# A change to a kernel

A Trainium2 kernel in raw Bass. Each change is traced through the code before it is run; then its result is given, and at the end why.

## The inputs

From the reference program:

~~~python
D_MODEL = 1024
BATCH = 1
SEQ = 256
DEPTH = 2
GRID_W = 64
CTX_LEN = 256
N_MIXERS = 3
N_MOD = 9
FFN_HIDDEN = 256 * ((8 * D_MODEL + 767) // 768)
FFN_RESIDUAL = 0.5
DN_HEAD_DIM = 128
DN_HEADS = D_MODEL // DN_HEAD_DIM
DN_CONV = 5
DN_CHUNK = 64
SWA_HEAD_DIM = 64
SWA_HEADS = D_MODEL // SWA_HEAD_DIM
SWA_KV_HEADS = SWA_HEADS // 4
WINDOW = 128
ATTN_BLOCK = 128
RET_HEADS = 4
RET_QK_DIM = D_MODEL // RET_HEADS
RET_V_DIM = 2 * RET_QK_DIM
RET_CHUNK = 128
ROPE_BASE = 10000.0
EPS = 1e-6
DEPTH_2 = 1
MEM_LEN = 256
NEG_INF = -1e30
CONV_DIM = D_MODEL
CONV_KERNEL = 31
SSD_INNER = 2 * D_MODEL
SSD_HEAD_DIM = 64
SSD_HEADS = SSD_INNER // SSD_HEAD_DIM
SSD_GROUPS = 4
SSD_STATE = 128
SSD_CONV = 4
SSD_CHUNK = 128
SSD_XBC = SSD_INNER + 2 * SSD_GROUPS * SSD_STATE
ATTN_HEADS = 16
ATTN_KV_HEADS = 4
ATTN_HEAD_DIM = 64
ATTN_DIM = ATTN_HEADS * ATTN_HEAD_DIM
ATTN_KV_DIM = ATTN_KV_HEADS * ATTN_HEAD_DIM
ATTN_WINDOW = 128
REL_BUCKETS = 32
REL_MAX_DIST = 128
XATTN_HEADS = 4
def setup_inputs(seed=0):
    out = dict(first_inputs(seed))
    for name, value in second_inputs(seed + 1).items():
        if name != "x":
            out[name + "_2"] = value
    return out
def setup_inputs(seed=0):
    import zlib
    import numpy as np
    out = dict(_drawn_inputs(seed))
    spreads = {}
    factors = {'norm_g': 5.744,
     'dn_o_gain': 8.0,
     'swa_q_gain': 8.0,
     'swa_k_gain': 8.0,
     'swa_sink': 8.0,
     'rel_table_2': 28.777,
     'norm_mix_2': 4.604,
     'gate_bias_2': 31.88,
     'conv_dw_b_2': 31.827,
     'conv_ln_g_2': 39.525,
     'conv_ln_b_2': 184.73,
     'ssd_conv_b_2': 32.759,
     'ssd_D_2': 200.0,
     'ssd_norm_g_2': 30.564,
     'attn_q_norm_2': 8.0,
     'attn_k_norm_2': 8.0,
     'attn_sinks_2': 200.0,
     'norm_xattn_2': 8.0,
     'norm_mem_2': 8.0,
     'xattn_q_norm_2': 8.0,
     'xattn_k_norm_2': 8.0,
     'norm_mlp_2': 14.176}
    for name, (base, spread) in spreads.items():
        noise = np.random.default_rng([zlib.crc32(name.encode()), seed]).standard_normal(out[name].shape)
        drawn = base * np.exp(spread * noise) if base else spread * noise
        out[name] = __import__('jax').numpy.asarray(drawn.astype(out[name].dtype))
    for name, factor in factors.items():
        out[name] = (out[name] * factor).astype(out[name].dtype)
    return out
~~~

## The kernel

This version passes the check below. Parts that the changes do not touch are left out, as marked.

~~~python
from contextlib import ExitStack
import concourse.bass as bass
from concourse import mybir
F32 = mybir.dt.float32
F32R = mybir.dt.float32r
ACT = mybir.ActivationFunctionType
ALU = mybir.AluOpType
AX_X = mybir.AxisListType.X
P = 128
D = 1024
KT = D // P
CTX, LAT = 256, 256
TOK = CTX + LAT
FFN = 2816
FT = FFN // P
EPS = 1e-6
BANK = 512
UNIT = 8
# ... lines 19 to 21 left out
CHUNKS = TOK // P
BLK, SMALL = 32, 5
# ... lines 24 to 30 left out
    def mark(self, *names):
        self.count += 1
        for name in names:
            assert self.steps.setdefault(name, self.count) == self.count, f"two steps are called {name}"
        return self.sem, 1
    def after(self, *name):
        if name not in self.steps:
            assert not self.counted, f"nothing makes {name}"
            return self.sem, 1
        return self.sem, self.steps[name]
class Feed:
    def __init__(self, plan):
        self.base, self.source = {}, []
# ... lines 44 to 47 left out
    def unit(self, stream, tile):
        return self.base[stream] + tile // UNIT
# ... lines 50 to 75 left out
        self.PE, self.AC, self.DV, self.PO = (
            Progress(sem(name), steps.setdefault(name, {}), counted)
            for name in ("pe_done", "act_done", "dve_done", "pool_done"))
# ... lines 79 to 85 left out
        self.X = f("residual", KT, TOK)
        self.W = f("weights_landing", LANDS, 1024)
        self.WH, self.WL = (f(n, SLOTS, 1024, dtype=F32R) for n in ("weights_hi", "weights_lo"))
        self.B = [ctx.enter_context(nc.psum_tensor(f"bank{b}", [P, BANK], F32)) for b in range(4)]
        self.upper = ctx.enter_context(nc.psum_tensor("upper_banks", [P, 4 * BANK], F32))
        self.B += [self.upper[:, b * BANK:(b + 1) * BANK] for b in range(4)]
        self.C = {}
# ... lines 93 to 101 left out
        self.mod, self.scale, self.gate = f("mod", 288), f("scale", 2, 3, 16), f("gate", 2, 3, 16)
        self.rms, self.rr = f("rms", 96), f("rr", 96)
        self.region = -(-nc.sbuf_base // 32) * 32
        self.region_end = nc.sbuf_top
        self.F = Feed([(n, dram[n]) for n in STREAMS])
# ... lines 107 to 112 left out
        at = self.at
        r = lambda name, kb, *shape: at(name, int(kb * KB), *shape, dtype=F32R)
        f = lambda name, kb, *shape: at(name, int(kb * KB), *shape)
        self.n_hi, self.n_lo = r("normed_hi", 0, KT, TOK), r("normed_lo", 16, KT, TOK)
        self.work = f("norm_work", 32, KT, TOK)
        self.hid_hi, self.hid_lo = r("hidden_hi", 32, FT, TOK), r("hidden_lo", 76, FT, TOK)
        self.sqs = f("square_sums", 133, TOK)
        self.sil, self.sq = f("silus", 120, 2, TOK), f("squares", 120, 2, TOK)
# ... lines 121 to 128 left out
        self.o_hi, self.o_lo = r("dn_o_hi", 32, KT, TOK), r("dn_o_lo", 48, KT, TOK)
# ... lines 130 to 140 left out
        self.vnew, self.vnd, self.S = ([f(f"dn_{n}{d}", 120 + m + .5 * d, P) for d in range(2)] for m, n in enumerate(("vnew", "vnd", "state")))
        self.osq, self.ostat = f("dn_osq", 124, TOK), f("dn_ostat", 123, 32)
        self.rope, self.window = f("rope", 124, 2, LAT), f("window", 126, 2, TOK)
# ... lines 144 to 162 left out
        self.cme, self.st = f("ssd_cme", 10, 3, 2, P), f("ssd_st", 15, 2, P)
# ... lines 164 to 173 left out
        self.relu, self.square = f("relus", 88, 4, LAT), f("relu_squares", 92, 4, LAT)
def feed_act(k, act, limit):
    F = k.F
    while F.hi_made < limit:
        u = F.hi_made
        act.wait_ge(k.landed[u % LANDS], 16 * (u // LANDS + 1))
        if u >= SLOTS:
            act.wait_ge(*k.PE.after("unit used", u - SLOTS))
        k.nc.scalar.activation(k.WH[:, u % SLOTS, :], k.W[:, u % LANDS, :], ACT.Copy).then_inc(*k.AC.mark(("unit hi", u)))
        F.hi_made += 1
def feed_pool(k, pool, limit):
    F = k.F
# ... lines 186 to 191 left out
def three(nc, out, lhs, rhs, start, stop):
    (lh, ll), (rh, rl) = lhs, rhs
    nc.tensor.matmul(out, ll, rh, start=start, stop=False, skip_group_check=True)
    nc.tensor.matmul(out, lh, rl, start=False, stop=False, skip_group_check=True)
    return nc.tensor.matmul(out, lh, rh, start=False, stop=stop, skip_group_check=True)
def tile_parts(k, pe, stream, tile, width=P):
    per = 1024 // width
    u, at = k.F.base[stream] + tile // per, tile % per * width
    if at == 0:
        pe.wait_ge(*k.PO.after("unit lo", u))
    return k.WH[:, u % SLOTS, at:at + width], k.WL[:, u % SLOTS, at:at + width]
def linear(k, pe, st, stream, n_tiles, depth, x, tokens, freed, ready=None, first=1, beside=None, banks=4):
# ... lines 204 to 207 left out
        mm = three(nc, k.B[n % banks][:, 0:tokens], w, x(d), d == 0, d == depth - 1)
# ... lines 209 to 215 left out
    def begin(n):
        if freed(n) is not None:
            pe.wait_ge(*freed(n))
    for n in range(first):
        begin(n)
    for d in range(depth):
        if ready is not None and ready(d) is not None:
            pe.wait_ge(*ready(d))
# ... lines 224 to 228 left out
    for n in range(first, n_tiles):
        begin(n)
        for d in range(depth):
# ... lines 232 to 237 stand in the diff
    nc = k.nc
    pe.wait_ge(k.ada_landed[u], 16)
    if u >= 4 and u % 4 == 0:
# ... lines 241 to 246 left out
    mm.then_inc(*k.PE.mark(("ada acc", u)))
# ... lines 248 to 255 left out
        mm = nc.tensor.matmul(k.B[7][:, 8 * m:8 * m + 8], k.pieces[:, m * P:(m + 1) * P], k.C["sel"], start=True, stop=True)
# ... lines 257 to 269 left out
    at = slice(4 * u - 12, 4 * u + 4)
# ... lines 271 to 298 left out
    first = a if p == 0 else min(rows_until(st, p - 2) + ROW_LANDS - 1 if p >= 2 else a + ROW_LANDS - 1, b)
# ... lines 300 to 320 left out
    tokens = src.shape[-1]
# ... lines 322 to 326 left out
def stat_pe(k, pe, st, d, tokens, bank=4):
    pe.wait_ge(*k.AC.after(st, "sq", d))
    for c in range(tokens // P):
        mm = k.nc.tensor.matmul(ck(k.B[bank], c), k.sq[:, d % 2, c * P:(c + 1) * P], k.C["ones"],
                                start=d == 0 and c == 0, stop=d == KT - 1, skip_group_check=True)
    mm.then_inc(*k.PE.mark((st, "stat", d)))
def busy_pe(k, n, bank=6):
    for _ in range(n):
        k.nc.tensor.matmul(k.B[bank][:, 0:256], k.C["ident"], k.C["cond_pack"][:, 0:256], start=True, stop=True)
def sums_pe(k, pe, st, tokens):
    for last, src in ((0, k.sqs), (1, k.sq[:, (KT - 1) % 2])):
        pe.wait_ge(*(k.AC.after(st, "sq", KT - 1) if last else k.DV.after(st, "sum", KT - 2)))
        for c in range(tokens // P):
            mm = k.nc.tensor.matmul(ck(k.B[4], c), ck(src, c), k.C["ones"],
                                    start=not last and c == 0, stop=last == 1, skip_group_check=True)
        if not last and st not in QUIET:
# ... lines 343 to 345 left out
    tokens = src.shape[-1]
# ... lines 347 to 351 left out
def sums_dve(k, dve, st, d, tokens):
    dve.wait_ge(*k.AC.after(st, "sq", d))
    if d >= 2:
        dve.wait_ge(*k.DV.after(st, "sum", d - 1))
    s = k.sqs[:, 0:tokens]
    k.nc.vector.tensor_tensor(s, s, k.sq[:, d % 2, 0:tokens], ALU.add).then_inc(*k.DV.mark((st, "sum", d)))
def rms_act(k, act, st, tokens, bank=4):
    act.wait_ge(*k.PE.after(st, "stat", KT - 1))
    n = tokens // P
    sums = k.B[bank][:].rearrange("p (c t) -> p c t", t=P)[:, 0:n, 0]
    k.nc.scalar.activation(k.rms[:, 0:n], sums, ACT.Sqrt, scale=1.0 / D, bias=k.C["eps"]).then_inc(*k.AC.mark((st, "rms")))
QUIET = ("norm00", "norm xattn")
def spread_pe(k, pe, st, tokens, bank=5):
    if st not in QUIET:
        busy_pe(k, 1)
    pe.wait_ge(*k.DV.after(st, "r"))
    for c in range(tokens // P):
        mm = k.nc.tensor.transpose(k.B[bank][:, c * P:(c + 1) * P], k.rr[:, c:c + 1].to_broadcast([P, P]), k.C["ident"])
    mm.then_inc(*k.PE.mark((st, "spread")))
    if st not in QUIET:
        busy_pe(k, BUSY[tokens])
BUSY = {TOK: 7, LAT: 4}
def norm_act(k, act, st, work, hi, parts):
    for d in range(KT):
        for n, (a, b, scale, shift) in enumerate(parts):
            act.wait_ge(*k.DV.after(st, "scaled", d, n))
            k.nc.scalar.activation(hi(d)[:, a:b], work(d)[:, a:b], ACT.Identity,
                                   bias=shift(d) if shift else 0.0).then_inc(*k.AC.mark((st, "hi", d, n)))
# ... lines 380 to 383 left out
def norm_scaled_dve(k, dve, st, d, src, work, parts, bank=5):
    if d == 0:
        dve.wait_ge(*k.PE.after(st, "spread"))
    for n, (a, b, scale, shift) in enumerate(parts):
# ... lines 388 to 390 left out
    for n, (a, b, scale, shift) in enumerate(parts):
# ... lines 392 to 399 left out
        if d and st in MODULATED:
            norm_low_dve(k, dve, st, d - 1, work, hi, lo, parts)
MODULATED = ("norm00", "norm01", "norm02", "norm10", "norm11", "norm12")
def norm_ready(k, st):
    return lambda d: (k.DV if st in MODULATED else k.PO).after(st, "lo", d)
def norm_pool(k, pool, st, work, hi, lo):
    if st in MODULATED:
        pool.wait_ge(*k.DV.after(st, "lo", KT - 1))
        return
    for d in range(KT):
        pool.wait_ge(*k.AC.after(st, "hi", d, 0))
        k.nc.gpsimd.tensor_tensor(lo(d), work(d), hi(d).bitcast(F32), ALU.subtract).then_inc(*k.PO.mark((st, "lo", d)))
def modulated(k, l, n, first=0):
    col = lambda c: lambda d: k.scale[:, l, n, 2 * d + c:2 * d + c + 1]
    shift = lambda c: lambda d: k.mod[:, ((l * 9 + n * 3) * KT + d) * 2 + c:((l * 9 + n * 3) * KT + d) * 2 + c + 1]
    return [(a - first, b - first, col(c), shift(c)) for c, (a, b) in enumerate(((0, CTX), (CTX, TOK))) if b > first]
def gated(k, l, n):
# ... lines 417 to 427 stand in the diff
        p = n // 2
        feed_act(k, act, k.F.ahead(stream, max(n + 1, 2) * KT))
        if n % 2 == 0:
            act.wait_ge(*k.PE.after(st, "acc", n))
# ... lines 432 to 434 left out
        else:
            act.wait_ge(*k.DV.after(st, "raw", p))
            nc.scalar.activation(hi(p), k.sil[:, p % 2, 0:tokens], ACT.Copy).then_inc(*k.AC.mark((st, "hi", p)))
# ... lines 438 to 447 left out
        nc.vector.tensor_tensor(lo(p), s, hi(p).bitcast(F32), ALU.subtract).then_inc(*k.DV.mark((st, "lo", p)))
        if st in ROWS:
# ... lines 450 to 452 left out
def down_freed(k, up, st):
    def freed(n):
        if n >= 4:
            return k.DV.after(st, "ev", n - 4)
        return k.DV.after(up, "raw", FT - 2 + n // 2) if n % 2 else k.AC.after(up, "silu", FT - 2 + n // 2)
    return freed
def down_ready(k, up):
    return lambda d: k.DV.after(up, "lo", max(d, FT - 3)) if d in (0, FT - 2, FT - 1) else None
def out_pe(k, pe, st, stream, depth, x, tokens, freed, ready, stat=None, first=1, beside=None, late=False):
    def after(n):
        if beside is not None:
            beside(n)
    linear(k, pe, st, stream, KT, depth, x, tokens, freed, ready, first=first, beside=after)
# ... lines 466 to 479 stand in the diff
        if gate is None:
            x = k.X[:, n, first:TOK]
            nc.vector.tensor_tensor(x, x, k.B[n % 4][:, 0:tokens], ALU.add).then_inc(*k.DV.mark((st, "ev", n)))
        else:
            for c, (a, b) in enumerate(((0, CTX), (CTX, TOK))):
                if b > first:
# ... lines 486 to 491 stand in the diff
flat = lambda t: t.rearrange("p a b -> p (a b)")
ck = lambda t, c: t[:, c * P:(c + 1) * P]
# ... lines 494 to 497 left out
def delta_pe(k, pe):
    nc, st = k.nc, "dn"
    def freed(n):
        if n < 4:
            return None
        m = n - 4
        return k.AC.after(st, "abt") if m == 0 else k.DV.after(st, "conv", m - 1) if m <= QKV else k.AC.after(st, "z", m - 1 - QKV)
    def beside(n):
        g = (n - 6) // 4
        if n >= 6 and n % 4 == 2 and g < 4:
            pe.wait_ge(*k.AC.after(st, "sq", 4 * g + 3))
            if g:
                pe.wait_ge(*k.AC.after(st, "norms", g - 1))
            for j in range(4):
                mm = nc.tensor.matmul(k.B[4][block(j), :], k.C["ones"][:, 0:BLK], k.sq4[:, j, :], start=True, stop=True)
            mm.then_inc(*k.PE.mark((st, "stat", g)))
        if n == 2:
            pe.wait_ge(*k.AC.after(st, "abt"))
            for c in range(CHUNKS):
                mm = nc.tensor.transpose(k.B[5][:, c * 32:(c + 1) * 32], k.abt[0:32, c * P:(c + 1) * P], k.C["ident"][0:32, 0:32])
            mm.then_inc(*k.PE.mark((st, "ab")))
        if n == 5:
            pe.wait_ge(*k.DV.after(st, "g"))
            for d in range(2):
                g = k.dg["g"][:].rearrange("p (c d h) -> p c d h", d=2, h=8)[:, :, d, :]
                nc.tensor.matmul(k.B[5][:, 128 + d * 32:160 + d * 32], k.C["until"][:, d, :], g, start=True, stop=True)
                mm = nc.tensor.matmul(k.B[5][:, 192 + d * 32:224 + d * 32], k.C["ones"], g, start=True, stop=True)
            mm.then_inc(*k.PE.mark((st, "sums")))
        g = n - QKV - 4
        if 0 <= g < 4:
            pe.wait_ge(*k.DV.after(st, "r", g))
            if g:
                pe.wait_ge(*k.DV.after(st, "normed", 4 * g - 1))
            for j in range(4):
# ... lines 532 to 539 stand in the diff
    ab = B[5][:, 0:128].rearrange("p (x w h) -> p x w h", w=2, h=8)
    for n in range(DN_TILES):
        feed_act(k, act, k.F.ahead("w_dn", max(n + 1, 2) * KT))
        if n == 0:
            act.wait_ge(*k.PE.after(st, "acc", 0))
            nc.scalar.activation(k.abt[0:32, :], B[0][0:32, :], ACT.Copy).then_inc(*k.AC.mark((st, "abt")))
# ... lines 546 to 578 left out
def short_conv(k, dve, st, name, n, bank, y, seqs, length, taps, mid, before):
    nc = k.nc
    tokens, width = seqs * length, taps.shape[1]
# ... lines 582 to 586 left out
    last = (st, "tap", n, mid)
# ... lines 588 to 592 left out
        last = (st, name, n) if j == others[-1] else (st, "tap", n, j)
# ... lines 594 to 596 left out
    nc, st = k.nc, "dn"
    B, dg, tmp, C = k.B, k.dg, k.ab_tmp, k.C
# ... lines 599 to 636 left out
        mm = k.nc.tensor.matmul(ck(bank, c), lhs[:, c, :], rhs[:, c, :], start=True, stop=True)
# ... lines 638 to 653 left out
        mm = k.nc.tensor.matmul(bank[to, c * 64:c * 64 + 64], lhs(c), rhs(c), start=True, stop=True)
# ... lines 655 to 657 left out
        mm = k.nc.tensor.transpose(ck(bank, c), src(c), k.C["ident"])
# ... lines 659 to 675 left out
    for bank, rhs, name, d in ((k.B[6], kh, "kk", 0), (k.B[7], qh, "kq", 1)):
# ... lines 677 to 721 left out
        mm = nc.tensor.matmul(ck(k.B[2 + d], c), k.Y[d][:, c, :], k.vtok[i % 2][:, c, :], start=c == 0, stop=True,
                              skip_group_check=True)
# ... lines 724 to 754 left out
        mm = k.nc.tensor.matmul(k.B[5][:, 256 + 64 * c:320 + 64 * c], ck(k.osq, c), k.C["ones"][:, 0:64], start=True, stop=True)
# ... lines 756 to 765 left out
        levels, after = i < DN_HEADS, i + 1 < DN_HEADS
# ... lines 767 to 798 left out
    ident = k.level[:, 2 * SMALL, :].unsqueeze(1).to_broadcast([P, CHUNKS, BLK])
# ... lines 800 to 807 left out
            nc.gpsimd.tensor_copy(ad[block(b)], k.at_[p][d][block(b), :, block(b)]).then_inc(*k.PO.mark(("head", i, "ad", d, b)))
# ... lines 809 to 812 left out
        nc.gpsimd.tensor_tensor(y[:], ad[:], level_mask(k, d, 0), ALU.mult).then_inc(*k.PO.mark(("head", i, "ym", d)))
        pool.wait_ge(*k.PO.after("head", i, "ym", d))
        nc.gpsimd.tensor_tensor(y[:], ident, y[:], ALU.subtract).then_inc(*k.PO.mark(("head", i, "y0", d)))
# ... lines 816 to 819 left out
        nc.gpsimd.tensor_tensor(k.lm[d][:, s - 1], k.ad[d][:], level_mask(k, d, s), ALU.mult).then_inc(*k.PO.mark(("head", i, "lm", s, d)))
# ... lines 821 to 876 left out
    def root(i, n):
        act.wait_ge(*k.DV.after("head", i, "ostat"))
        at = slice(4 * (i + 1 - n), 4 * (i + 1))
        nc.scalar.activation(k.rms[:, at], k.ostat[:, at], ACT.Sqrt, scale=1.0 / P, bias=k.C["eps"]).then_inc(*k.AC.mark(("head", i, "rms")))
# ... lines 881 to 1057 left out
def heads_end_dve(k, dve):
# ... lines 1059 to 1063 left out
    for i in range(DN_HEADS):
        z = k.z[:, i, :]
        dve.wait_ge(*k.PE.after("head", i, "spread"))
        nc.vector.tensor_tensor(z, z, k.B[4 + i % 4][:], ALU.mult).then_inc(*k.DV.mark(("head", i, "out")))
def heads_end_pool(k, pool):
    for i in range(DN_HEADS):
        pool.wait_ge(*k.AC.after("head", i, "o hi"))
        k.nc.gpsimd.tensor_tensor(k.o_lo[:, i, :], k.z[:, i, :], k.o_hi[:, i, :].bitcast(F32),
                                  ALU.subtract).then_inc(*k.PO.mark(("head", i, "o lo")))
HEAD = 64
Q_HEADS = [h for pair in range(2) for i in range(4) for h in (8 * pair + i, 8 * pair + 4 + i)]
class Window:
    def __init__(self, k, st, q, keys, v, o, sc, pt, cols, n_tokens, first, blocks, gains, sink, streams, source):
        self.st, self.q, self.keys, self.v, (self.o_hi, self.o_lo) = st, q, keys, v, o
        self.sc, self.pt, self.cols = sc, pt, cols
# ... lines 1079 to 1084 stand in the diff
    pe.wait_ge(*k.AC.after(st, name + " sq", n))
    for c in range(chunks):
        mm = k.nc.tensor.matmul(k.B[bank][:, at + 2 * c:at + 2 * c + 2], k.sq[:, n % 2, c * P:(c + 1) * P], sel,
                                start=True, stop=True)
    mm.then_inc(*k.PE.mark((st, name + " stat", n)))
def small_spread_pe(k, pe, st, name, n, chunks, bank, col, to):
    pe.wait_ge(*k.DV.after(st, name + " r", n))
    for c in range(chunks):
        for hh in range(2):
# ... lines 1094 to 1100 stand in the diff
    def key_norm(n):
        small_stat_pe(k, pe, st, "k", n, kt, sel, 4, 8 * n)
    def key_spread(n):
# ... lines 1104 to 1120 stand in the diff
        pe.wait_ge(*k.DV.after(st, "k normed", n))
        if n:
            pe.wait_ge(*k.DV.after(st, "k roped", n - 1))
# ... lines 1124 to 1130 left out
    def beside(n):
        if n < 2:
            key_spread(n)
        if w.rope and 1 <= n < 3:
            if n == 1:
                pe.wait_ge(*k.AC.after(st, "v", kt - 1))
            turn(n - 1)
        if n >= 1:
            small_stat_pe(k, pe, st, "q", n - 1, qt, sel, 4, 16 + 4 * (n - 1))
        if n >= 2:
            q_spread(n - 2)
        if w.rope and n >= 3:
            q_turn(n - 3)
        if w.rope and n == 5:
            pe.wait_ge(*k.DV.after(st, "k roped", 1))
            band_pe(k, pe)
# ... lines 1147 to 1161 left out
def window_project_act(k, act, w):
    nc, st = k.nc, w.st
    kt, qt = w.n_tokens // P, LAT // P
    def square(name, n, tile):
        tokens = tile.shape[-1]
        if name == "k" or n >= 2:
            if name == "q" or n >= 2:
                act.wait_ge(*k.PE.after(st, name + " stat", n - 2))
        else:
            act.wait_ge(*k.PE.after(st, "k stat", n))
        act.wait_ge(*k.AC.after(*((st, "k", n) if name == "k" else (st + " q", "ev", n))))
        nc.scalar.activation(k.sq[:, n % 2, 0:tokens], tile, ACT.Square).then_inc(*k.AC.mark((st, name + " sq", n)))
    def root(name, n, at, width):
        act.wait_ge(*k.PE.after(st, name + " stat", 1 if name == "k" else n))
        scale, eps = (1.0 / HEAD, "eps") if name == "k" else (1.0, "eps_width")
        nc.scalar.activation(k.rms[:, at:at + width], k.B[4][:, at:at + width], ACT.Sqrt, scale=scale,
                             bias=k.C[eps]).then_inc(*k.AC.mark((st, name + " rms", n)))
    feed_act(k, act, k.F.ahead(w.streams[0], 2 * KT))
    for n in range(2):
        act.wait_ge(*k.PE.after(st + " k", "acc", n))
        nc.scalar.activation(w.keys[:, n, :], k.B[n][:, 0:w.n_tokens], ACT.Copy).then_inc(*k.AC.mark((st, "k", n)))
        square("k", n, w.keys[:, n, :])
    feed_act(k, act, k.F.ahead(w.streams[1], 2 * KT))
    for n in range(2):
# ... lines 1186 to 1192 stand in the diff
        nc.scalar.activation(w.q[:, n, :], k.B[n % 4][:, 0:LAT], ACT.Copy).then_inc(*k.AC.mark((st + " q", "ev", n)))
        square("q", n, w.q[:, n, :])
        if n:
# ... lines 1196 to 1199 left out
def window_project_dve(k, dve, w, fill=lambda n: None):
    nc, st, C = k.nc, w.st, k.C
    kt, qt = w.n_tokens // P, LAT // P
    def inverse(name, n, at, width):
        dve.wait_ge(*k.AC.after(st, name + " rms", n))
        nc.vector.reciprocal(k.rr[:, at:at + width], k.rms[:, at:at + width]).then_inc(*k.DV.mark((st, name + " r", n)))
    def scaled(name, n, tile, gain):
        dve.wait_ge(*k.PE.after(st, name + " spread", n))
        nc.vector.scalar_tensor_tensor(tile, tile, gain, k.B[5][:, 0:tile.shape[-1]], ALU.mult, ALU.mult).then_inc(*k.DV.mark((st, name + " normed", n)))
# ... lines 1209 to 1709 left out
    def square(j):
        act.wait_ge(*k.PO.after("ssd", "y2", j))
        if j >= 2:
            act.wait_ge(*k.PE.after("ssd", "stat", j - 2))
        nc.scalar.activation(k.sq[:, j % 2, 0:LAT], k.z2[:, j, :], ACT.Square).then_inc(*k.AC.mark(("ssd", "sq", j)))
# ... lines 1715 to 1830 left out
    def low(t):
        dve.wait_ge(*k.AC.after("ssd", "y hi", t))
        nc.vector.tensor_tensor(k.y_lo[:, t, :], k.xbc[:, t, :], k.y_hi[:, t, :].bitcast(F32), ALU.subtract).then_inc(*k.DV.mark(("ssd", "y lo", t)))
# ... lines 1834 to 2045 left out
def mlp2_pe(k, pe):
    freed = lambda n: k.DV.after("up2", "square", n - 8) if n >= 8 else None
# ... lines 2048 to 2051 left out
def mlp2_act(k, act):
    nc = k.nc
    def high(n):
        act.wait_ge(*k.DV.after("up2", "square", n))
        nc.scalar.activation(k.mh_hi[:, n, :], k.square[:, n % 4, :], ACT.Copy).then_inc(*k.AC.mark(("up2", "hi", n)))
# ... lines 2057 to 2066 left out
def mlp2_dve(k, dve):
    nc = k.nc
    def low(n):
        dve.wait_ge(*k.AC.after("up2", "hi", n))
        nc.vector.tensor_tensor(k.mh_lo[:, n, :], k.square[:, n % 4, :], k.mh_hi[:, n, :].bitcast(F32), ALU.subtract).then_inc(*k.DV.mark(("up2", "lo", n)))
# ... lines 2072 to 2080 left out
MLPS = {"mlp00": ("norm00", "up00", "down00", 0, 0, TOK, "norm01"),
# ... lines 2082 to 2084 left out
def first_norm(k, tokens):
    a = TOK - tokens
    return (lambda d: k.X[:, d, a:TOK], lambda d: k.work[:, d, 0:tokens], lambda d: k.n_hi[:, d, a:TOK], lambda d: k.n_lo[:, d, a:TOK])
# ... lines 2088 to 2091 left out
        return (lambda p: k.hid_hi[:, p, :], lambda p: k.hid_lo[:, p, :])
    return (lambda p: k.hid1_hi[:, p, :], lambda p: k.hid1_lo[:, p, :])
def mlp_pe(k, pe, st):
# ... lines 2095 to 2102 stand in the diff
    out_act(k, act, st + " down", "w_" + down, FT, tokens, stat=after)
def mlp_dve(k, dve, st):
    norm, up, down, l, n, tokens, after = MLPS[st]
# ... lines 2106 to 2108 left out
def mlp_pool(k, pool, st, between=None):
    norm, up, down, l, n, tokens, after = MLPS[st]
# ... lines 2111 to 2139 left out
def start_dve(k, dve):
    src, work, hi, lo = first_norm(k, TOK)
# ... lines 2142 to 2148 left out
    dve.wait_ge(*k.DV.after("ada scale", 0, 0))
    for d in range(KT):
        norm_scaled_dve(k, dve, "norm00", d, src, work, modulated(k, 0, 0))
        if d:
            norm_low_dve(k, dve, "norm00", d - 1, work, hi, lo, modulated(k, 0, 0))
    norm_low_dve(k, dve, "norm00", KT - 1, work, hi, lo, modulated(k, 0, 0))
def pe_program(k, pe):
# ... lines 2156 to 2174 stand in the diff
           lambda d: k.DV.after("swa", "o lo", d), stat="norm12", first=4)
    spread_pe(k, pe, "norm12", LAT)
    mlp_pe(k, pe, "mlp11")
# ... lines 2178 to 2196 left out
def norm_of_act(k, act, st, tokens, where, parts):
    src, work, hi, lo = where
    rms_act(k, act, st, tokens)
    norm_act(k, act, st, work, hi, parts)
def act_program(k, act):
    swa, attn = windows(k)
# ... lines 2203 to 2218 stand in the diff
    norm_of_act(k, act, "norm12", LAT, first_norm(k, LAT), modulated(k, 1, 2, CTX))
    mlp_act(k, act, "mlp11")
    norm_of_act(k, act, "norm mix", LAT, second_norm(k), gains_of(k, "norm_mix"))
# ... lines 2222 to 2237 left out
def norm_of_dve(k, dve, st, tokens, where, parts):
    src, work, hi, lo = where
    norm_dve(k, dve, st, src, work, hi, lo, tokens, parts)
def dve_program(k, dve):
# ... lines 2242 to 2258 stand in the diff
    norm_of_dve(k, dve, "norm12", LAT, first_norm(k, LAT), modulated(k, 1, 2, CTX))
    mlp_dve(k, dve, "mlp11")
    norm_of_dve(k, dve, "norm mix", LAT, second_norm(k), gains_of(k, "norm_mix"))
# ... lines 2262 to 2280 left out
def pool_program(k, pool):
    norm = lambda st, where: norm_pool(k, pool, st, *where[1:])
    first, lat, second = first_norm(k, TOK), first_norm(k, LAT), second_norm(k)
# ... lines 2284 to 2299 stand in the diff
    out_pool(k, pool, "w_swa_out", KT)
    norm("norm12", lat)
    mlp_pool(k, pool, "mlp11")
# ... lines 2303 to 2316 left out
def sp_program(k, sp, out):
    F, dram = k.F, k.dram
    def load(u):
        if u >= LANDS:
            sp.wait_ge(*k.PO.after("unit lo", u - LANDS))
        sp.dma_start(k.W[:, u % LANDS, :], F.source[u]).then_inc(k.landed[u % LANDS], 16)
    def level():
        sp.wait_ge(*k.DV.after("ada mod", ROWS["mlp00"][1] // KT - 1))
        sp.dma_start(k.level[:], dram["late_level"]).then_inc(k.level_landed, 16)
    def rope():
        sp.wait_ge(*k.DV.after("ada mod", ROWS["mlp10"][1] // KT - 1))
# ... lines 2328 to 2334 stand in the diff
        sp.wait_ge(*k.PE.after("attn out", "acc", KT - 1))
        sp.dma_start(k.mem[:], dram["late_mem"]).then_inc(k.mem_landed, 16)
    skew = k.nc.dram_tensor(f"skew{int(k.counted)}", [P, 16, 384], F32, kind="Internal").ap()
    late = {F.base["w_dn"] + 27: level, F.base["w_down10"] + 10: rope, F.base["w_swa_q"]: rel,
            F.base["w_swa_out"] + 4: lambda: band_rows_sp(k, sp, skew),
            F.base["w_swa_out"] + 6: lambda: band_shift_sp(k, sp, skew), F.base["w_conv_out"] + 6: mem}
    sp.dma_start(k.C["cond_pack"][:], dram["cond_pack"]).then_inc(k.cond_landed, 16)
    for u in range(2):
        ada_dma(k, sp, u)
    sp.dma_start(k.X[:], dram["tokens"]).then_inc(k.tokens_landed, 16)
# ... lines 2345 to 2377 left out
FIRST = {"w_dn": 2, "w_dn_out": 4, "w_swa_k": 2, "w_swa_out": 4, "w_glu": 4, "w_k": 2, "w_ssd_out": 4,
         "w_mix": 4, "w_xo": 4, "w_mlp_up": 4, "w_up00": 2, "w_up01": 2, "w_up10": 2, "w_up11": 2}
def pack(t, name, w):
    import numpy as np
    depth, n, first = w.shape[0] // P, w.shape[1] // P, FIRST.get(name, 1)
# ... lines 2383 to 2467 left out
def layout_second(I, c, t):
    import numpy as np
    I = {n[:-2]: (a if n in ("mem_2", "rel_table_2") else a[0]) for n, a in I.items() if n.endswith("_2")}
# ... lines 2471 to 2515 left out
~~~

## The check

Each version is built for the chip and then run in the instruction-level simulator with its race detector on. The run must end, and the outputs must be finite and agree with the reference within bounds. A version can fail by a data race, a semaphore race, a deadlock, NaN or inf, wrong values, a read of memory that it has not written, or a refusal by the build. The simulator fills memory that was never written with NaN and refuses most reads of bytes that still belong to an earlier tile. The race detector takes semaphore waits and drains, with what follows from them, as order. Queue order serves between TensorE's matmuls and transposes, except in the row-tile case below; on another engine it does not order a compute instruction's write after an earlier compute instruction's read, whatever the distance. It also counts as data races, when nothing orders them, two engines on one PSUM bank and 32-partition quadrant, reads included; two matmuls from different row tiles of one tiling mode into one bank and quadrant; and two Pool instructions in which different Q7 cores both read or both write the same 16 partitions, the cores being counted from each operand's start partition. A wait on an engine's compute instruction covers its earlier compute instructions. Most reads of SBUF or PSUM bytes last written under another tensor's name are refused, padding included.

## Change 1, to the kernel above

~~~diff
--- before.py
+++ after.py
@@ -232,6 +232,188 @@
             one(n, d)
         if beside is not None:
             beside(n)
+def half_tokens(c):
+    return slice(c * CTX, (c + 1) * CTX)
+def linear_halves(k, pe, st, stream, n_tiles, depth, x, freed, norm, beside=None):
+    nc = k.nc
+    def part(n, d, c):
+        t = d * 2 + n if n < 2 else n * depth + d
+        w = tile_parts(k, pe, stream, t)
+        mm = three(nc, k.B[n][:, half_tokens(c)], w, [a[:, half_tokens(c)] for a in x(d)], d == 0 and c == 0, d == depth - 1)
+        names = []
+        if c and t % UNIT == UNIT - 1:
+            names.append(("unit used", k.F.unit(stream, t)))
+        if c and d == depth - 1:
+            names.append((st, "acc", n))
+        if names:
+            mm.then_inc(*k.PE.mark(*names))
+    def begin(n):
+        if freed(n) is not None:
+            pe.wait_ge(*freed(n))
+    begin(0)
+    begin(1)
+    for d in range(depth):
+        pe.wait_ge(*k.DV.after(norm, "lo", d, 0))
+        part(0, d, 0)
+        part(1, d, 0)
+        if d == SUMS_AT:
+            half_sums_pe(k, pe, norm, 1)
+    half_spread_pe(k, pe, norm, 1)
+    for n in range(2, 4):
+        begin(n)
+        for d in range(depth):
+            part(n, d, 0)
+    for d in range(depth):
+        pe.wait_ge(*k.DV.after(norm, "lo", d, 1))
+        part(0, d, 1)
+        part(1, d, 1)
+    for n in range(2, 4):
+        for d in range(depth):
+            part(n, d, 1)
+    if beside is not None:
+        for n in range(4):
+            beside(n)
+    for n in range(4, n_tiles):
+        begin(n)
+        for d in range(depth):
+            t = n * depth + d
+            mm = three(nc, k.B[n % 4][:], tile_parts(k, pe, stream, t), x(d), d == 0, d == depth - 1)
+            names = []
+            if t % UNIT == UNIT - 1:
+                names.append(("unit used", k.F.unit(stream, t)))
+            if d == depth - 1:
+                names.append((st, "acc", n))
+            if names:
+                mm.then_inc(*k.PE.mark(*names))
+        if beside is not None:
+            beside(n)
+SUMS_AT = 3
+LATE = {"norm01": (KT - 1,), "norm02": (KT - 2, KT - 1), "norm10": (KT - 1,), "norm11": (KT - 1,)}
+def half_sums_pe(k, pe, norm, c):
+    late = LATE[norm]
+    pe.wait_ge(*k.DV.after(norm, "sum", late[0] - 1))
+    for n in (None,) + late:
+        if n is not None:
+            pe.wait_ge(*k.AC.after(norm, "sq", n, c))
+        src = k.sqs if n is None else k.sq[:, n % 2]
+        for at in (2 * c, 2 * c + 1):
+            mm = k.nc.tensor.matmul(ck(k.B[4], at), ck(src, at), k.C["ones"], start=n is None and at == 0, stop=n == KT - 1,
+                                    skip_group_check=True)
+    mm.then_inc(*k.PE.mark((norm, "stat", c)))
+def half_spread_pe(k, pe, norm, c):
+    pe.wait_ge(*k.DV.after(norm, "r", c))
+    if c:
+        pe.wait_ge(*k.DV.after(norm, "scaled", KT - 1, 0))
+    for at in (2 * c, 2 * c + 1):
+        mm = k.nc.tensor.transpose(ck(k.B[5], at), k.rr[:, at:at + 1].to_broadcast([P, P]), k.C["ident"])
+    mm.then_inc(*k.PE.mark((norm, "spread", c)))
+def out_halves_pe(k, pe, st, stream, depth, x, freed, ready, norm, first=1):
+    late = LATE[norm]
+    linear(k, pe, st, stream, late[0], depth, x, TOK, freed, ready, first=first)
+    split = -(late[0] * depth) % UNIT if len(late) == 1 else 0
+    early, rest = range(split), range(split, depth)
+    order = [(n, c, d) for c in range(2) for n in late for d in early]
+    front = [(n, 0, d) for n in late for d in rest]
+    back = [(n, 1, d) for n in late for d in rest]
+    pe.wait_ge(*freed(late[0]))
+    for n, c, d in order + front:
+        if c == 1 and d == 0:
+            pe.wait_ge(*k.DV.after(st, "ev", late[0] - 1))
+        late_part(k, pe, st, stream, depth, x, norm, n, c, d)
+    for at, (n, c, d) in enumerate(back):
+        if at == 5:
+            half_sums_pe(k, pe, norm, 0)
+        if at == 9:
+            half_spread_pe(k, pe, norm, 0)
+        if len(late) > 1 and at == 0:
+            pe.wait_ge(*freed(late[1]))
+        late_part(k, pe, st, stream, depth, x, norm, n, c, d)
+def late_part(k, pe, st, stream, depth, x, norm, n, c, d):
+    t = n * depth + d
+    w = tile_parts(k, pe, stream, t)
+    mm = three(k.nc, late_bank(k, norm, n, c), w, [a[:, half_tokens(c)] for a in x(d)], d == 0 and n == LATE[norm][0], d == depth - 1)
+    names = []
+    if c and t % UNIT == UNIT - 1:
+        names.append(("unit used", k.F.unit(stream, t)))
+    if d == depth - 1:
+        names.append((st, "acc", n, c))
+    if names:
+        mm.then_inc(*k.PE.mark(*names))
+def late_act(k, act, norm, stream, parts):
+    late, base = LATE[norm], k.F.base[stream]
+    rms = lambda c: slice(2 * c, 2 * c + 2)
+    def square(n, c):
+        act.wait_ge(*k.DV.after(norm, "ev", n, c))
+        if c == 0:
+            act.wait_ge(*k.DV.after(norm, "sum", n - 2))
+        k.nc.scalar.activation(k.sq[:, n % 2, half_tokens(c)], k.X[:, n, half_tokens(c)], ACT.Square).then_inc(*k.AC.mark((norm, "sq", n, c)))
+    def root(c):
+        act.wait_ge(*k.PE.after(norm, "stat", c))
+        sums = k.B[4][:].rearrange("p (c t) -> p c t", t=P)[:, rms(c), 0]
+        k.nc.scalar.activation(k.rms[:, rms(c)], sums, ACT.Sqrt, scale=1.0 / D, bias=k.C["eps"]).then_inc(*k.AC.mark((norm, "rms", c)))
+    def high(d, c):
+        act.wait_ge(*k.DV.after(norm, "scaled", d, c))
+        k.nc.scalar.activation(k.n_hi[:, d, half_tokens(c)], scaled_at(k, d), ACT.Identity,
+                               bias=parts[c][3](d)).then_inc(*k.AC.mark((norm, "hi", d, c)))
+    feed_act(k, act, base + 2)
+    k.nc.scalar.activation(k.rms[:, 95:96], k.C["eps"], ACT.Sqrt)
+    for n in late:
+        square(n, 0)
+    root(0)
+    feed_act(k, act, base + 3)
+    for d in range(KT):
+        if d == 4:
+            for n in late:
+                square(n, 1)
+        if d == KT - 1:
+            root(1)
+        high(d, 0)
+    feed_act(k, act, base + 4)
+    for d in range(KT):
+        high(d, 1)
+def scaled_at(k, d):
+    return k.B[6 + d % 2][:, 0:CTX]
+def late_bank(k, norm, n, c):
+    late = LATE[norm]
+    if len(late) == 1:
+        return k.B[3 - c][:, half_tokens(c)]
+    return k.B[2 + c][:, half_tokens(n - late[0])]
+def late_dve(k, dve, st, norm, gate, parts):
+    nc, late = k.nc, LATE[norm]
+    def evict(n, c):
+        dve.wait_ge(*k.PE.after(st, "acc", late[-1], c))
+        x = k.X[:, n, half_tokens(c)]
+        nc.vector.scalar_tensor_tensor(x, late_bank(k, norm, n, c), gate(n, c), x, ALU.mult,
+                                       ALU.add).then_inc(*k.DV.mark((norm, "ev", n, c)))
+    def inverse(c):
+        dve.wait_ge(*k.AC.after(norm, "rms", c))
+        r = slice(2 * c, 2 * c + 2)
+        nc.vector.reciprocal(k.rr[:, r], k.rms[:, r]).then_inc(*k.DV.mark((norm, "r", c)))
+    def scaled(d, c):
+        if d == 0:
+            dve.wait_ge(*k.PE.after(norm, "spread", c))
+        if c or d >= 2:
+            dve.wait_ge(*k.DV.after(norm, "lo", (d - 2) % KT, c if d >= 2 else 0))
+        nc.vector.scalar_tensor_tensor(scaled_at(k, d), k.X[:, d, half_tokens(c)], parts[c][2](d), k.B[5][:, half_tokens(c)], ALU.mult,
+                                       ALU.mult).then_inc(*k.DV.mark((norm, "scaled", d, c)))
+    def low(d, c):
+        dve.wait_ge(*k.AC.after(norm, "hi", d, c))
+        nc.vector.scalar_tensor_tensor(k.n_lo[:, d, half_tokens(c)], scaled_at(k, d), parts[c][3](d),
+                                       k.n_hi[:, d, half_tokens(c)].bitcast(F32), ALU.add, ALU.subtract).then_inc(*k.DV.mark((norm, "lo", d, c)))
+    for n in late:
+        evict(n, 0)
+    inverse(0)
+    for c in range(2):
+        scaled(0, c)
+        for d in range(KT):
+            if d + 1 < KT:
+                scaled(d + 1, c)
+            low(d, c)
+            if c == 0 and d == 2:
+                for n in late:
+                    evict(n, 1)
+            if c == 0 and d == 6:
+                inverse(1)
 def ada_dma(k, eng, u):
     eng.dma_start(k.ada[u][:], k.dram["w_ada"][u]).then_inc(k.ada_landed[u], 16)
 def ada_pe(k, pe, u):
@@ -417,11 +599,14 @@
     return lambda d, c: k.gate[:, l, n, 2 * d + c:2 * d + c + 1]
 def up_freed(k, st):
     return lambda n: None if n < 4 else (k.DV.after(st, "raw", (n - 4) // 2) if n % 2 else k.AC.after(st, "silu", (n - 4) // 2))
-def up_pe(k, pe, st, stream, x, tokens, ready):
+def up_pe(k, pe, st, stream, x, tokens):
     def beside(n):
         if n == 0 and st in ROWS:
             rows_pe(k, pe, st)
-    linear(k, pe, st, stream, 2 * FT, KT, x, tokens, up_freed(k, st), ready, first=2, beside=beside)
+    if MLPS[st][0] in LATE:
+        linear_halves(k, pe, st, stream, 2 * FT, KT, x, up_freed(k, st), MLPS[st][0], beside)
+    else:
+        linear(k, pe, st, stream, 2 * FT, KT, x, tokens, up_freed(k, st), norm_ready(k, MLPS[st][0]), first=2, beside=beside)
 def up_act(k, act, st, stream, tokens, hi):
     nc = k.nc
     for n in range(2 * FT):
@@ -466,14 +651,15 @@
     if stat and not late:
         sums_pe(k, pe, stat, tokens)
 def out_act(k, act, st, stream, depth, tokens, stat=None, first=1):
-    for n in range(KT):
+    for n in range(LATE[stat][0] if stat in LATE else KT):
         feed_act(k, act, k.F.ahead(stream, max(n + 1, first) * depth) - (1 if n == KT - 1 else 0))
         if stat:
             sums_act(k, act, stat, n, k.X[:, n, TOK - tokens:TOK], k.DV.after(st, "ev", n))
 def out_dve(k, dve, st, tokens, gate=None, stat=None):
     nc = k.nc
     first = TOK - tokens
-    for n in range(KT):
+    tiles = LATE[stat][0] if stat in LATE else KT
+    for n in range(tiles):
         if stat and n >= 2:
             sums_dve(k, dve, stat, n - 1, tokens)
         dve.wait_ge(*k.PE.after(st, "acc", n))
@@ -486,6 +672,8 @@
                     x = k.X[:, n, a:b]
                     nc.vector.scalar_tensor_tensor(x, k.B[n % 4][:, a - first:b - first], gate(n, c), x, ALU.mult,
                                                    ALU.add).then_inc(*k.DV.mark(*([(st, "ev", n)] if c else [])))
+    if stat in LATE:
+        sums_dve(k, dve, stat, tiles - 1, tokens)
 def out_pool(k, pool, stream, depth):
     feed_pool(k, pool, k.F.ahead(stream, KT * depth) - 1)
 QKV, DN_TILES = 24, 33
@@ -532,8 +720,7 @@
                 pick = k.C["ident"][block(j), j * BLK:j * BLK + 1].to_broadcast([BLK, P])
                 mm = nc.tensor.matmul(k.B[4 + j][:], pick, k.norms[block(j), g, :], start=True, stop=True)
             mm.then_inc(*k.PE.mark((st, "spread", g)))
-    linear(k, pe, st, "w_dn", DN_TILES, KT, lambda d: (k.n_hi[:, d, :], k.n_lo[:, d, :]), TOK, freed,
-           norm_ready(k, "norm01"), first=2, beside=beside)
+    linear_halves(k, pe, st, "w_dn", DN_TILES, KT, lambda d: (k.n_hi[:, d, :], k.n_lo[:, d, :]), freed, "norm01", beside)
 def delta_act(k, act):
     nc, st = k.nc, "dn"
     B, dg, tmp = k.B, k.dg, k.ab_tmp
@@ -1079,6 +1266,7 @@
         self.n_tokens, self.first, self.blocks = n_tokens, first, blocks
         self.gains, self.sink, self.streams, self.x = gains, sink, streams, source
         self.rope = st == "swa"
+        self.vbank = 2 if self.rope else 6
 def small_stat_pe(k, pe, st, name, n, chunks, sel, bank, at):
     if name == "q":
         pe.wait_ge(*(k.AC.after(st, "q rms", n - 1) if n else k.AC.after(st, "k rms", 1)))
@@ -1094,7 +1282,7 @@
             r = k.rr[:, col + 2 * c + hh:col + 2 * c + hh + 1].to_broadcast([P, HEAD])
             mm = k.nc.tensor.matmul(half(k.B[bank], hh)[:, to + c * P:to + (c + 1) * P], r, k.C["ident"], start=True, stop=True)
     mm.then_inc(*k.PE.mark((st, name + " spread", n)))
-def window_project_pe(k, pe, w, ready, before):
+def window_project_pe(k, pe, w, norm, before):
     nc, st, x = k.nc, w.st, w.x
     kt, qt = w.n_tokens // P, LAT // P
     sel = k.C["sel64"]
@@ -1104,17 +1292,39 @@
         if n:
             pe.wait_ge(*k.DV.after(st, "k normed", n - 1))
         small_spread_pe(k, pe, st, "k", n, kt, 5, 8 * n, 0)
-    linear(k, pe, st + " k", w.streams[0], 2, KT, lambda d: [t[:, d, 0:w.n_tokens] for t in x], w.n_tokens,
-           before, ready, first=2)
-    if not w.rope:
+    def value(d, chunks, last):
+        wv = tile_parts(k, pe, w.streams[1], d, 256)
+        for c in chunks:
+            mm = three(nc, k.B[w.vbank + c // 2][:, c % 2 * 256:c % 2 * 256 + 256], [t[:, d, c * P:(c + 1) * P] for t in x], wv,
+                       d == 0 and c % 2 == 0, d == KT - 1)
+        if last and d % 4 == 3:
+            mm.then_inc(*k.PE.mark(("unit used", k.F.base[w.streams[1]] + d // 4), *([(st, "v")] if d == KT - 1 else [])))
+    if w.rope:
+        for c in range(2):
+            for d in range(KT):
+                pe.wait_ge(*k.DV.after(norm, "lo", d, c))
+                for n in range(2):
+                    mm = three(nc, k.B[n][:, half_tokens(c)], tile_parts(k, pe, w.streams[0], 2 * d + n),
+                               [t[:, d, half_tokens(c)] for t in x], d == 0 and c == 0, d == KT - 1)
+                    names = []
+                    if c and (2 * d + n) % UNIT == UNIT - 1:
+                        names.append(("unit used", k.F.unit(w.streams[0], 2 * d + n)))
+                    if c and d == KT - 1:
+                        names.append((st + " k", "acc", n))
+                    if names:
+                        mm.then_inc(*k.PE.mark(*names))
+                if c == 0 and d == SUMS_AT:
+                    half_sums_pe(k, pe, norm, 1)
+            if c == 0:
+                half_spread_pe(k, pe, norm, 1)
+            for d in range(KT):
+                value(d, (2 * c, 2 * c + 1), c)
+    else:
+        linear(k, pe, st + " k", w.streams[0], 2, KT, lambda d: [t[:, d, 0:w.n_tokens] for t in x], w.n_tokens,
+               before, first=2)
         pe.wait_ge(*k.DV.after("conv", 3))
-    for d in range(KT):
-        wv = tile_parts(k, pe, w.streams[1], d, 256)
-        for c in range(kt):
-            mm = three(nc, k.B[6 + c // 2][:, c % 2 * 256:c % 2 * 256 + 256], [t[:, d, c * P:(c + 1) * P] for t in x], wv,
-                       d == 0 and c % 2 == 0, d == KT - 1)
-        if d % 4 == 3:
-            mm.then_inc(*k.PE.mark(("unit used", k.F.base[w.streams[1]] + d // 4), *([(st, "v")] if d == KT - 1 else [])))
+        for d in range(KT):
+            value(d, range(kt), True)
     for n in range(2):
         key_norm(n)
     def turn(n):
@@ -1186,7 +1396,7 @@
         root("k", n, 8 * n, 2 * kt)
     for c in range(kt):
         act.wait_ge(*k.PE.after(st, "v"))
-        nc.scalar.activation(w.v[:, c, :], k.B[6 + c // 2][:, c % 2 * 256:c % 2 * 256 + 256], ACT.Copy).then_inc(*k.AC.mark((st, "v", c)))
+        nc.scalar.activation(w.v[:, c, :], k.B[w.vbank + c // 2][:, c % 2 * 256:c % 2 * 256 + 256], ACT.Copy).then_inc(*k.AC.mark((st, "v", c)))
     for n in range(KT):
         feed_act(k, act, k.F.ahead(w.streams[2], (n + 1) * KT))
         act.wait_ge(*k.PE.after(st + " q", "acc", n))
@@ -2095,8 +2305,12 @@
     norm, up, down, l, n, tokens, after = MLPS[st]
     a = TOK - tokens
     hi, lo = hidden(k, tokens)
-    up_pe(k, pe, st, "w_" + up, lambda d: (k.n_hi[:, d, a:TOK], k.n_lo[:, d, a:TOK]), tokens, norm_ready(k, norm))
-    out_pe(k, pe, st + " down", "w_" + down, FT, lambda d: (hi(d), lo(d)), tokens, down_freed(k, st, st + " down"), down_ready(k, st), stat=after)
+    up_pe(k, pe, st, "w_" + up, lambda d: (k.n_hi[:, d, a:TOK], k.n_lo[:, d, a:TOK]), tokens)
+    rest = ("w_" + down, FT, lambda d: (hi(d), lo(d)))
+    if after in LATE:
+        out_halves_pe(k, pe, st + " down", *rest, down_freed(k, st, st + " down"), down_ready(k, st), after)
+    else:
+        out_pe(k, pe, st + " down", *rest, tokens, down_freed(k, st, st + " down"), down_ready(k, st), stat=after)
 def mlp_act(k, act, st):
     norm, up, down, l, n, tokens, after = MLPS[st]
     up_act(k, act, st, "w_" + up, tokens, hidden(k, tokens)[0])
@@ -2156,19 +2370,15 @@
     swa, attn = windows(k)
     start_pe(k, pe)
     mlp_pe(k, pe, "mlp00")
-    spread_pe(k, pe, "norm01", TOK)
     pe.wait_ge(k.pack_landed, 16)
     delta_pe(k, pe)
     heads_pe(k, pe)
     heads_end_pe(k, pe)
-    out_pe(k, pe, "dn out", "w_dn_out", KT, lambda d: (k.o_hi[:, d, :], k.o_lo[:, d, :]), TOK,
-           lambda n: k.DV.after("dn out", "ev", n - 4) if n >= 4 else None, lambda d: k.PO.after("head", d, "o lo"), stat="norm02", first=4)
-    spread_pe(k, pe, "norm02", TOK)
+    out_halves_pe(k, pe, "dn out", "w_dn_out", KT, lambda d: (k.o_hi[:, d, :], k.o_lo[:, d, :]),
+                  lambda n: k.DV.after("dn out", "ev", n - 4) if n >= 4 else None, lambda d: k.PO.after("head", d, "o lo"), "norm02", first=4)
     mlp_pe(k, pe, "mlp01")
-    spread_pe(k, pe, "norm10", TOK)
     mlp_pe(k, pe, "mlp10")
-    spread_pe(k, pe, "norm11", TOK)
-    window_project_pe(k, pe, swa, norm_ready(k, "norm11"), lambda n: None)
+    window_project_pe(k, pe, swa, "norm11", lambda n: k.AC.after("swa", "v", 2 * n - 3))
     window_heads_pe(k, pe, swa)
     out_pe(k, pe, "swa out", "w_swa_out", KT, lambda d: (k.o1_hi[:, d, :], k.o1_lo[:, d, :]), LAT,
            lambda n: k.DV.after("swa out", "ev", n - 4) if n >= 4 else k.DV.after("swa", "max", KT - 1, n),
@@ -2203,16 +2413,16 @@
     start_act(k, act)
     norm_act(k, act, "norm00", *first_norm(k, TOK)[1:3], modulated(k, 0, 0))
     mlp_act(k, act, "mlp00")
-    norm_of_act(k, act, "norm01", TOK, first_norm(k, TOK), modulated(k, 0, 1))
+    late_act(k, act, "norm01", "w_dn", modulated(k, 0, 1))
     act.wait_ge(k.pack_landed, 16)
     delta_act(k, act)
     heads_act(k, act)
     out_act(k, act, "dn out", "w_dn_out", KT, TOK, stat="norm02", first=4)
-    norm_of_act(k, act, "norm02", TOK, first_norm(k, TOK), modulated(k, 0, 2))
+    late_act(k, act, "norm02", "w_up01", modulated(k, 0, 2))
     mlp_act(k, act, "mlp01")
-    norm_of_act(k, act, "norm10", TOK, first_norm(k, TOK), modulated(k, 1, 0))
+    late_act(k, act, "norm10", "w_up10", modulated(k, 1, 0))
     mlp_act(k, act, "mlp10")
-    norm_of_act(k, act, "norm11", TOK, first_norm(k, TOK), modulated(k, 1, 1))
+    late_act(k, act, "norm11", "w_swa_k", modulated(k, 1, 1))
     window_project_act(k, act, swa)
     window_heads_act(k, act, swa)
     out_act(k, act, "swa out", "w_swa_out", KT, LAT, stat="norm12", first=4)
@@ -2242,17 +2452,17 @@
     swa, attn = windows(k)
     start_dve(k, dve)
     mlp_dve(k, dve, "mlp00")
-    norm_of_dve(k, dve, "norm01", TOK, first_norm(k, TOK), modulated(k, 0, 1))
+    late_dve(k, dve, "mlp00 down", "norm01", gated(k, 0, 0), modulated(k, 0, 1))
     dve.wait_ge(k.pack_landed, 16)
     delta_dve(k, dve)
     heads_dve(k, dve)
     heads_end_dve(k, dve)
     out_dve(k, dve, "dn out", TOK, gated(k, 0, 1), "norm02")
-    norm_of_dve(k, dve, "norm02", TOK, first_norm(k, TOK), modulated(k, 0, 2))
+    late_dve(k, dve, "dn out", "norm02", gated(k, 0, 1), modulated(k, 0, 2))
     mlp_dve(k, dve, "mlp01")
-    norm_of_dve(k, dve, "norm10", TOK, first_norm(k, TOK), modulated(k, 1, 0))
+    late_dve(k, dve, "mlp01 down", "norm10", gated(k, 0, 2), modulated(k, 1, 0))
     mlp_dve(k, dve, "mlp10")
-    norm_of_dve(k, dve, "norm11", TOK, first_norm(k, TOK), modulated(k, 1, 1))
+    late_dve(k, dve, "mlp10 down", "norm11", gated(k, 1, 0), modulated(k, 1, 1))
     window_project_dve(k, dve, swa)
     window_heads_dve(k, dve, swa, swa_mask(k))
     out_dve(k, dve, "swa out", LAT, gated(k, 1, 1), "norm12")
@@ -2284,16 +2494,12 @@
     feed_pool(k, pool, LANDS)
     norm("norm00", first)
     mlp_pool(k, pool, "mlp00")
-    norm("norm01", first)
     feed_pool(k, pool, k.F.ahead("w_dn", DN_TILES * KT))
     heads_pool(k, pool)
     heads_end_pool(k, pool)
     out_pool(k, pool, "w_dn_out", KT)
-    norm("norm02", first)
     mlp_pool(k, pool, "mlp01")
-    norm("norm10", first)
     mlp_pool(k, pool, "mlp10")
-    norm("norm11", first)
     for stream in ("w_swa_k", "w_swa_v"):
         feed_pool(k, pool, k.F.ahead(stream, 2 * KT))
     feed_pool(k, pool, k.F.ahead("w_swa_q", KT * KT))
@@ -2328,7 +2534,7 @@
         sp.dma_start(k.rope[:], dram["late_rope"]).then_inc(k.rope_landed, 16)
         sp.dma_start(k.window[:], dram["late_window"]).then_inc(k.rope_landed, 16)
     def rel():
-        sp.wait_ge(*k.DV.after("mlp10 down", "ev", KT - 1))
+        sp.wait_ge(*k.DV.after("norm11", "ev", KT - 1, 1))
         for t, name in ((k.bucket[0:BUCKETS, :], "late_bucket"), (k.rel[0:BUCKETS, :], "late_rel_table")):
             sp.dma_start(t, dram[name]).then_inc(k.rel_landed, 16)
     def mem():
~~~

### Trace

1. The diff in order.
- `linear_halves`: the first four output tiles go to B0–B3, one 256-token half at a time. `half_sums_pe` uses B4 and `half_spread_pe` uses B5.
- `out_halves_pe`/`late_part`: the last one or two residual tiles, by halves, in B2/B3.
- `late_act`/`late_dve`: norm chain by halves. The scaled value is now in PSUM B6/B7 instead of `work`; `rms`, `rr`, `sq`, `n_hi`, `n_lo` and X are touched.
- `up_pe`, `delta_pe`: call `linear_halves`.
- `out_act`, `out_dve`: stop at `LATE[stat][0]`, and one extra `sums_dve` is added.
- `Window.vbank` and `window_project_pe`: swa values move from B6/B7 to B2/B3.
- Programs: old spread and norm calls replaced, Pool norm waits dropped.
- `rel()`: waits on `("norm11","ev",7,1)`.

2. Late tiles with one late tile (norm01, norm10, norm11; depth 22). `split = -(7*22) % 8` = -154 % 8 = 6. Early d 0–5 are t 154–159, closing unit 19 in both halves; the rest, t 160–175, fill units 20 and 21. The c=0 half uses B3[0:256], after `freed(7)` = ev 3. The c=1 half uses B2[256:512]; it starts in `order`, where `c == 1 and d == 0` waits for ev 6, the last reader of B2. Start is at d=0 in each bank. `evict(7,0)` reads B3 while PE writes B2, so the banks differ.

3. Two late tiles (norm02; depth 8). Split is 0, so `order` is empty. Does the missing c=1 wait matter? `back` first waits `freed(late[1])` = ev 3, and c=1 uses B3, whose last reader is ev 3. B2 for c=0 waits ev 2. Tile 6 starts each bank; tile 7 writes the other columns with clear bits and overwrites. The Trainium skill's PSUM page allows one `first_mm` for groups in disjoint columns.

4. Slots. SLOTS is left out, so the peak is counted. `linear_halves` holds units base..base+3: tiles 0 and 1 give t=2d+n in 0–15, tiles 2 and 3 units 2 and 3. FIRST is 2 for w_dn, w_up01, w_up10 and w_swa_k, so packing matches. Could ACT block on feeding? With four slots, `feed_act(base + 2)` needs unit base-3, finished before any late square is needed. `base + 3` needs base-2, marked at `back` index 7, between the sums (5) and the spread (9); the spread's `r` needs only root(0), issued before that feed. `base + 4` needs the end of `back`, past the spread. No cycle at four; fewer would not hold the tiles, and the constant is unprinted.

5. Cycle test over the second half. PE at d=3 waits `sq(n,1)`. ACT makes it before high(4,0), after DVE's `evict(n,1)`, issued after low(2,0). PE then marks stat 1; ACT's root(1) comes before high(7,0). DVE's inverse(1) follows low(6,0), whose high(6,0) precedes root(1). scaled(7,0) is issued before low(6,0), so the spread's wait on it is met. PE's stat needs only lo(3,0). The order closes.

6. B4. c=0: `start` only for `n is None and at == 0`, clearing the bank; columns of at 1 overwrite, and c=1's at 2 and 3 also find clear bits. Could PE write B4 while ACT reads root(0)? PE waits `sq(n,1)`, later on ACT than root(0), and a wait covers earlier ones.

7. B5. The second spread waits `("scaled", KT - 1, 0)`, so DVE no longer reads the first half in that bank. DVE's scaled(0,1) waits spread 1.

8. B6/B7. scaled(d) writes B[6+d%2]; d≥2 waits lo(d-2,c), and low waited for high, so both readers of the slot are done. For c=1, d=0 waits lo(6,0) and d=1 waits lo(7,0). While ACT reads one bank for high(d), DVE writes the other with scaled(d+1). low(d) reads after the `hi` wait, itself after scaled(d). PE does not touch these banks: the `busy_pe` calls of these norms are gone with the removed spreads and sums, and `rows_pe` comes after lo(7,1). Operands: scaled reads X from SBUF and B5; low reads one PSUM tensor and n_hi. That is one PSUM input each, with a four-byte write into PSUM, which the skill's PSUM page permits.

9. Squares. sq[n%2] is rewritten by tile 7 after sum 5, or by tile 6 after sum 4; `sums_dve` now reaches sum 6 (norm02: sum 5), the name `half_sums_pe` waits on. ACT writes half 1 only after root(0) has waited for stat 0, so PE's reads of half 0 are done; the bytes are disjoint as well. X tile 7, half 1, is written before sq, rms, r and spread 1, so scaled(7,1) reads it behind waits.

10. `linear_halves` WAR. Parts 0 and 1 follow lo(0,0), after evictions of B0/B1. B2/B3 follow lo(7,0) and r(1), hence `evict(n,1)`. c=1 matmuls overwrite clear columns. `beside(2)` in delta waits for abt, which needs acc 0 and, through the feed before it, the use of units base and base+1, all already marked; B4/B5 are idle after lo(7,1).

11. Swa. K uses B0/B1 per half, V uses B2/B3 with start at c%2==0, d=0. `(st,"v")` is marked once, at c=1, d=7. The q tiles reuse B2/B3; the new `before` gives v 1 for n=2 and v 3 for n=3, the last copies of each bank. The line that calls it for q is left out, as is attn's call; for attn `ready` is dropped while conv waits precede the values.

12. Removed Pool waits. Pool's feeds wait for ACT's `unit hi`; `heads_pool`'s first lines are partly left out, but its printed operations wait on head results. `work` is no longer written in these norms, and n_hi/n_lo (0–32 KiB) are apart from hidden (32 KiB up) and `dn_o` (32–64 KiB), which PE may still be reading.

13. Names. ev 7 and acc 7 of the shortened stages disappear. The printed user, `rel()`, was moved; evict(7,1) waits acc(7,1), so PE is done with hidden. Some other SP waits, and the pack load, are left out.

14. Weighing. No printed line shows a fault. The riskiest new access is the scaled value in B6/B7 shared by DVE and ACT, closed by the `lo` wait in `scaled`. What remains is an unseen wait on an old name and the left-out q banks. The forecast is a pass.

Verdict before the run: it passes the check (chance of passing: 77 in 100).

### Result

The version passed the check. It also gave the right result on a Trainium2 chip.

## Why change 1 passed

A near version failed with a data race:

~~~text
PsumBankConflict: PSUM bank conflict (core 0): DVE READ(bank2) and the earlier PE WRITE(bank2) both use PSUM bank 2, partitions 0-31, and nothing orders them: the earlier instruction is PE instruction #6003 and engine DVE is only synchronized with PE instructions through #5984.
Prior Instruction I-15055 :  PE Matmult out=[dt.float32@bank2_set+256:[[512, 128], [1, 256]]] in=[dt.float32r@dn_o_hi_84_set+3072:[[4096, 128], [1, 256]], dt.float32r@weights_lo_set+2816:[[4096, 128], [1, 128]]] start_tensor_calc=False stop_tensor_calc=False tile_size=(128, 128) tile_position=(0, 0) 
[cut]
~~~

From that version to this one:

~~~diff
--- before.py
+++ after.py
@@ -382,5 +382,5 @@
     nc, late = k.nc, LATE[norm]
     def evict(n, c):
-        dve.wait_ge(*k.PE.after(st, "acc", n, c))
+        dve.wait_ge(*k.PE.after(st, "acc", late[-1], c))
         x = k.X[:, n, half_tokens(c)]
         nc.vector.scalar_tensor_tensor(x, late_bank(k, norm, n, c), gate(n, c), x, ALU.mult,
~~~

The tightest place is "norm02", where `LATE` gives two tiles, 6 and 7. There `late_bank` returns `k.B[2 + c][:, half_tokens(n - late[0])]`, so for c=0 tile 6 lies in B2 columns 0–255 and tile 7 in columns 256–511 of the same bank. PE writes them in turn, as `front` runs all eight d of tile 6 and then tile 7.

`evict` waits `k.PE.after(st, "acc", late[-1], c)`. For tile 6 that is the count of tile 7's last matmul in the half, so DVE reads B2 only when PE has finished the whole bank. PE then moves to B3, and returns to B2 only after `r` 1, behind `evict(n, 1)`.

The near version waited on `n`. Its message names a PE write at `bank2_set+256`, the tile 7 columns, with `dn_o_hi` offset 3072 = 6·512, so d=6. DVE was synchronized through #5984; if that ends tile 6, six depths of three matmuls follow and #6003 is the first matmul of d=6, which agrees.

Disjoint columns do not help: the check and the Trainium skill's PSUM page both forbid two engines on one bank and quadrant at once. With one late tile, `n` equals `late[-1]` and the halves use different banks.

The trace in hindsight. The forecast was right, but no step closed the deciding risk. Step 3 tested the two-tile bank only for start bits and earlier readers. It never asked whether DVE reads tile 6 while PE writes tile 7 in B2; the separate-bank argument of step 2 covers one late tile only.

Step 6 reaches a right answer by an argument that does not cover every write: "PE waits `sq(n,1)`, later on ACT than root(0)". The `n is None` matmuls of `half_sums_pe` write B4 before that wait. The earlier PE wait on `lo` (d, 0) closes it, since those values follow root(0).

Steps 4, 11, 12 and 13 leaned on left-out lines. The message's weights row of 4096 elements, 4·1024, confirms four slots. The pass shows no failure from the unseen waits or the q banks.

To carry over. When a change puts two accumulating tiles in one PSUM bank and quadrant, check that the engine evacuating the first waits for the last matmul into that bank, not merely for its own tile, or that PE waits for the evacuation before it writes the bank again.
